# A change to a kernel

A Trainium2 kernel in Tile. Each change is traced through the code before it is run; then its result is given, and at the end why.

## The inputs

From the reference program:

~~~python
D_MODEL = 1024
BATCH = 1
SEQ = 256
DEPTH = 2
N_MIXERS = 2
A_CONFIGS = ((128, 1), (512, 4), (2048, 16))
A_GROUPS = len(A_CONFIGS)
A_HEADS = 16
A_HEAD_DIM = D_MODEL // A_HEADS
A_WIDTH = A_HEADS * A_HEAD_DIM
N_BUCKETS = 32
MAX_DISTANCE = 2048
B_HEADS = 4
B_DK = D_MODEL // 2 // B_HEADS
B_DV = D_MODEL // B_HEADS
B_QK = B_HEADS * B_DK
B_V = B_HEADS * B_DV
B_GATE_RANK = 16
B_TAU = 16.0
B_CHUNK = 64
B_IN = 2 * B_QK + B_V + B_GATE_RANK + B_V
D_FF = 2816
CONV_W = 3
EPS = 1e-6
NEG_INF = -1e30
N_A = (DEPTH + 1) // 2
N_B = DEPTH // 2
kernel_name = "hybrid_dilated_gla_convffn"
_drawn_inputs = setup_inputs
def setup_inputs(seed: int = 0) -> dict:
    key = jax.random.key(seed)
    ks = jax.random.split(key, 24)
    f32 = jnp.float32
    nrm = lambda k, shape, s: jax.random.normal(k, shape, f32) * s
    D = D_MODEL
    return {
        "x": nrm(ks[0], (BATCH, SEQ, D), 1.0),
        "c": nrm(ks[1], (BATCH, D), 1.0),
        "w_in_a": nrm(ks[2], (N_A, D, A_GROUPS * 3 * A_WIDTH), D ** -0.5),
        "w_out_a": nrm(ks[3], (N_A, A_WIDTH, D), A_WIDTH ** -0.5),
        "rel_bias": nrm(ks[4], (N_BUCKETS, A_GROUPS * A_HEADS), 0.5),
        "w_in_b": nrm(ks[5], (N_B, D, B_IN), D ** -0.5),
        "w_gate_b": nrm(ks[6], (N_B, B_GATE_RANK, B_QK), B_GATE_RANK ** -0.5),
        "b_gate_b": nrm(ks[7], (N_B, B_QK), 0.1),
        "gnorm_b": 1.0 + nrm(ks[8], (N_B, B_DV), 0.02),
        "w_out_b": nrm(ks[9], (N_B, B_V, D), B_V ** -0.5),
        "norm_mix": 1.0 + nrm(ks[10], (DEPTH, D), 0.02),
        "norm_ffn": 1.0 + nrm(ks[11], (DEPTH, D), 0.02),
        "w_ada": nrm(ks[12], (DEPTH, D, 6 * D), 0.5 * D ** -0.5),
        "b_ada": nrm(ks[13], (DEPTH, 6 * D), 0.02),
        "w_up": nrm(ks[14], (DEPTH, D, 2 * D_FF), D ** -0.5),
        "conv_w": nrm(ks[15], (DEPTH, CONV_W, 2 * D_FF), CONV_W ** -0.5),
        "conv_b": nrm(ks[16], (DEPTH, 2 * D_FF), 0.02),
        "w_down": nrm(ks[17], (DEPTH, D_FF, D), D_FF ** -0.5),
        "norm_final": 1.0 + nrm(ks[18], (D,), 0.02),
    }
def setup_inputs(seed=0):
    import zlib
    import numpy as np
    out = dict(_drawn_inputs(seed))
    spreads = {}
    factors = {'b_gate_b': 6.001,
     'gnorm_b': 8.0,
     'norm_mix': 6.756,
     'norm_ffn': 6.659,
     'conv_b': 6.834,
     'norm_final': 2.894}
    for name, (base, spread) in spreads.items():
        noise = np.random.default_rng([zlib.crc32(name.encode()), seed]).standard_normal(out[name].shape)
        drawn = base * np.exp(spread * noise) if base else spread * noise
        out[name] = __import__('jax').numpy.asarray(drawn.astype(out[name].dtype))
    for name, factor in factors.items():
        out[name] = (out[name] * factor).astype(out[name].dtype)
    return out
~~~

## The kernel

This version passes the check below.

~~~python
import math
from contextlib import ExitStack, contextmanager
import numpy as np
import concourse.bass as bass
import concourse.tile as tile
from concourse import mybir
from concourse.masks import make_identity
from concourse._compat import with_exitstack
F32 = mybir.dt.float32
EXP_LN = "natural_log_exp_and_others"
F32R = mybir.dt.float32r
U32 = mybir.dt.uint32
AF = mybir.ActivationFunctionType
ALU = mybir.AluOpType
P = 128
D = 1024
T = 256
KT = D // P
E = 64
NPAIR = 8
NG = 3
FF = 2816
NFF = FF // P
NH_B = 4
CH = 64
EPS = 1e-6
NEG = -1e30
CONFIGS = ((128, 1), (512, 4), (2048, 16))
N_BUCKETS = 32
MAX_DISTANCE = 2048
ROWS = ((0, 512), (2, 128), (1, 128))
NROW = 768
KEYS = T + 2 * CH
C_BADA = 0
C_NMIX = C_BADA + 96
C_NFFN = C_NMIX + 16
C_NFIN = C_NFFN + 16
C_BG = C_NFIN + 8
C_GN = C_BG + 4
C_CW = C_GN + 2
C_CB = C_CW + 2 * 3 * 44
C_END = C_CB + 2 * 44
ADA_ORDER = [x for kt in range(KT) for x in ((0, kt), (1, kt))]
ADA_ORDER += [(2, kt) for kt in range(KT)]
ADA_ORDER += [x for kt in range(KT) for x in ((3, kt), (4, kt))]
ADA_ORDER += [(5, kt) for kt in range(KT)]
@with_exitstack
def trunk(ctx: ExitStack, tc: tile.TileContext, I, out):
    nc = tc.nc
    PSUM = bass.MemoryType.PSUM
    const = ctx.enter_context(tc.tile_pool(name="const", bufs=1))
    state = ctx.enter_context(tc.tile_pool(name="state", bufs=1))
    wraw = ctx.enter_context(tc.tile_pool(name="wraw", bufs=4))
    wspl = ctx.enter_context(tc.tile_pool(name="wspl", bufs=3))
    tmp = ctx.enter_context(tc.tile_pool(name="tmp", bufs=3))
    psum = ctx.enter_context(tc.tile_pool(name="psum", bufs=2, space=PSUM))
    dram = ctx.enter_context(tc.tile_pool(name="dram", bufs=1, space=bass.MemoryType.DRAM))
    cycle = iter("pstpstst" * 1000)
    def bank(name="ps", tag=None):
        tag = tag or next(cycle)
        return psum.tile([P, 512], F32, tag=tag, name=name, bufs={"p": 2, "s": 3, "t": 3}[tag])
    mm = nc.tensor.matmul
    def exp_ln_after(last):
        with tc.issue_after(last.ins):
            nc.scalar.preload_act_table_set(EXP_LN)
    c_row = wspl.tile([P, 2048], F32, tag="whi", name="c_row")
    nc.sync.dma_start(c_row[:1, :D], I["c"])
    x_all = state.tile([P, KT, T], F32, name="x_all")
    x = [x_all[:, kt, :] for kt in range(KT)]
    for i in range(2):
        nc.sync.dma_start(x_all[:, 4 * i : 4 * i + 4, :], I["xT"][:, 4 * i : 4 * i + 4, :])
    small = const.tile([P, C_END], F32, name="small")
    nc.sync.dma_start(small[:, :C_CW], I["small"][:, :C_CW])
    def col(at):
        return small[:, at : at + 1]
    ones_d = const.tile([P, P], F32, name="ones_d")
    nc.vector.memset(ones_d, 1.0 / D)
    eps = const.tile([P, 1], F32, name="eps")
    nc.vector.memset(eps, EPS)
    ident = const.tile([P, P], F32, name="ident")
    make_identity(nc, ident)
    c_bc = const.tile([P, D], F32, name="c_bc")
    for n in range(2):
        ps = bank("cb", "t")
        mm(ps, ones_d[:1, :], c_row[:1, 512 * n : 512 * n + 512], start=True, stop=True)
        silu = nc.scalar.activation(c_bc[:, 512 * n : 512 * n + 512], ps, AF.Silu, scale=float(D))
    exp_ln_after(silu)
    mod = {}
    def ada_chunk(l, n, engines="vv"):
        raw = wraw.tile([P, 2048], F32, tag="raw", name="ada_raw")
        nc.sync.dma_start(raw, I["w_ada"][l, n])
        for s in range(2):
            piece, kt = ADA_ORDER[2 * n + s]
            dot = tmp.tile([P, 1], F32, tag="dot", name="dot", bufs=4)
            w = raw[:, D * s : D * s + D]
            if engines[s] == "v":
                nc.vector.tensor_tensor_reduce(
                    w, w, c_bc, op0=ALU.mult, op1=ALU.add, scale=1.0, scalar=0.0, accum_out=dot,
                )
            else:
                nc.gpsimd.tensor_tensor(w, w, c_bc, op=ALU.mult)
                nc.scalar.activation(w, w, AF.Identity, accum_out=dot)
            m = state.tile([P, 1], F32, tag=f"mod{l}{piece}{kt}", name="mod")
            b = col(C_BADA + 48 * l + 8 * piece + kt)
            if piece in (1, 4):
                g = col((C_NMIX if piece == 1 else C_NFFN) + 8 * l + kt)
                sc = tmp.tile([P, 1], F32, tag="sc", name="sc", bufs=4)
                nc.vector.tensor_scalar(sc, dot, b, 1.0, op0=ALU.add, op1=ALU.add)
                nc.vector.tensor_tensor(m, sc, g, op=ALU.mult)
            else:
                nc.vector.tensor_tensor(m, dot, b, op=ALU.add)
            mod[l, piece, kt] = m
    last_load = [None]
    def split(src, n, dmas=1):
        raw = wraw.tile([P, 2048], F32, tag="raw", name="raw")
        for i in range(dmas):
            c = slice(n * i // dmas, n * (i + 1) // dmas)
            last_load[0] = nc.sync.dma_start(raw[:, c], src[:, c])
        hi = wspl.tile([P, 2048], F32R, tag="whi", name="whi")
        lo = wspl.tile([P, 2048], F32R, tag="wlo", name="wlo")
        for i in range(0, n, n // 2):
            c = slice(i, i + n // 2)
            nc.scalar.copy(hi[:, c], raw[:, c])
        for i in range(0, n, n // 2):
            c = slice(i, i + n // 2)
            nc.vector.tensor_tensor(lo[:, c], raw[:, c], hi[:, c].bitcast(F32), op=ALU.subtract)
        return hi, lo
    def mm3(ps, a, b, start, stop):
        mm(ps, a[0], b[0], start=start, stop=False)
        mm(ps, a[0], b[1], start=False, stop=False)
        return mm(ps, a[1], b[0], start=False, stop=stop)
    def hpart(name, dt, n=KT):
        return [state.tile([P, T], dt, tag=f"{name}{k}", name=name) for k in range(n)]
    norm_ops = []
    def rstd_of(squares, n=D, tag=None):
        ps = bank("ms", tag)
        for i, sq in enumerate(squares):
            a = mm(ps[:, :T], ones_d, sq, start=(i == 0), stop=(i == len(squares) - 1))
        ln = tmp.tile([P, T], F32, tag="ln", name="ln", bufs=2)
        nc.scalar.activation(ln, ps[:, :T], AF.Ln, bias=eps[:, 0:1], scale=D / n)
        r = tmp.tile([P, T], F32, tag="rstd", name="rstd", bufs=2)
        norm_ops[:] = a, nc.scalar.activation(r, ln, AF.Exp, scale=-0.5)
        return r
    sums = {}
    def add_square(kt):
        sq = tmp.tile([P, T], F32, tag="sq", name="sq")
        i = nc.scalar.activation(sq, x[kt], AF.Square)
        part = 0 if kt < 3 else 1 if kt < 7 else 2
        if kt in (0, 3, 7):
            sums[part] = sq
        else:
            acc = tmp.tile([P, T], F32, tag="sqacc", name="sqacc")
            (nc.gpsimd if kt < 3 else nc.vector).tensor_tensor(acc, sums[part], sq, op=ALU.add)
            sums[part] = acc
        if kt < 6:
            squared[0] = i
    def shift(pool, columns):
        pad = pool.tile([P, columns], F32, tag=f"pad{len(pads)}", name="pad")
        pads.append(pad)
    pads = []
    shift(state, 16)
    h_hi, h_lo = hpart("hhi", F32R), hpart("hlo", F32R)
    shift(state, 16)
    def by_residue(ap):
        return ap.rearrange("p (i r) -> p r i", r=4)
    def in_order(ap):
        return ap.rearrange("p (r i) -> p i r", r=4)
    def grouped(ap):
        return ap.rearrange("p (r i) -> p r i", r=4)
    def as_tokens(ap):
        return ap.rearrange("p (i r) -> p i r", r=4)
    chain = {}
    squared = [None, None]
    @contextmanager
    def behind(*those):
        with ExitStack() as st:
            for i in those:
                st.enter_context(tc.issue_after(i.ins))
            yield
    def normed(l, sub, r, kt):
        xr = tmp.tile([P, T], F32, tag="xr", name="xr")
        a, sh = mod[l, 3 * sub + 1, kt], mod[l, 3 * sub, kt]
        nc.vector.scalar_tensor_tensor(xr, x[kt], a[:, 0:1], r, op0=ALU.mult, op1=ALU.mult)
        src, hi, lo = xr[:, :], h_hi[kt][:, :], h_lo[kt][:, :]
        if (l, sub) == (0, 0):
            src, hi, lo = by_residue(src), grouped(hi), grouped(lo)
        i = nc.scalar.activation(hi, src, AF.Identity, bias=sh[:, 0:1])
        j = nc.vector.scalar_tensor_tensor(
            lo, src, sh[:, 0:1], hi.bitcast(F32), op0=ALU.add, op1=ALU.subtract
        )
        chain[kt] = chain[7] = i, j
        return h_hi[kt], h_lo[kt]
    def keep_warm(n):
        ps = bank("warm")
        for i in range(n):
            mm(ps[:, :P], ones_d, ones_d, start=True, stop=True)
    def all_normed(l, sub):
        r = rstd_of([sums[0], sums[1], sums[2]])
        with behind(norm_ops[0]):
            keep_warm(6)
        return [normed(l, sub, r, kt) for kt in range(KT)]
    def residual(l, sub, kt, ps):
        g = mod[l, 3 * sub + 2, kt]
        i = nc.vector.scalar_tensor_tensor(x[kt], ps, g[:, 0:1], x[kt], op0=ALU.mult, op1=ALU.add)
        if kt < 6:
            squared[1] = i
    def parts(w, at, n=P):
        return w[0][:, at : at + n], w[1][:, at : at + n]
    tab = const.tile([33, 48], F32, name="tab")
    nc.sync.dma_start(tab[:32, :], I["rel_bias"])
    nc.vector.memset(tab[32:33, :], 1.0)
    oh = wspl.tile([P, 2048], F32, tag="whi", name="oh")
    nc.sync.dma_start(oh[:33, :NROW], I["onehot"])
    rows_d = dram.tile([16, NROW], F32, name="rows_d")
    at_pool = tc.tile_pool(name="att", bufs=2)
    att = at_pool.__enter__()
    rows = att.tile([16, NROW], F32, tag="pt", name="rows")
    def load_bias(u):
        b = att.tile([P, KEYS + 3], F32, tag="bias", name="bias")
        r = rows_d[:, :]
        for hh in range(2):
            own, at = slice(CH * hh, CH * hh + CH), r.offset + (2 * u + hh) * NROW
            nc.sync.dma_start(b[own, 2 * CH :], bass.AP(r.tensor, at, [[4, CH], [1, T + 3]]))
            nc.sync.dma_start(b[own, 0 : 2 * CH].rearrange("p (g x) -> p g x", g=2),
                              bass.AP(r.tensor, at + 512, [[1, CH], [P, 2], [1, CH]]))
        return b[:, :]
    sq = wspl.tile([P, 2048], F32, tag="wlo", name="sq").rearrange("p (k t) -> p k t", k=KT)
    nc.vector.tensor_tensor(sq[:, 0:4, :], x_all[:, 0:4, :], x_all[:, 0:4, :], op=ALU.mult)
    nc.scalar.activation(sq[:, 4:8, :], x_all[:, 4:8, :], AF.Square)
    for n in (4, 2, 1):
        nc.vector.tensor_tensor(sq[:, 0:n, :], sq[:, 0:n, :], sq[:, n : 2 * n, :], op=ALU.add)
    r = rstd_of([sq[:, 0, :]])
    w0, h = [], []
    for kt in range(KT):
        ada_chunk(0, kt)
        h.append(normed(0, 0, r, kt))
        w0.append(split(I["w0"][kt], 15 * P, dmas=1 if kt else 2))
    with behind(*norm_ops):
        at = 0
        for g, n in ROWS:
            ps = bank("rows", "s")
            c = slice(at, at + n)
            mm(ps[:16, :n], tab[:, 16 * g : 16 * g + 16], oh[:33, c], start=True, stop=True)
            nc.scalar.copy(rows[:, c], ps[:16, :n])
            at += n
    with tc.issue_after(last_load[0].ins):
        nc.sync.dma_start(rows_d, rows)
        nc.sync.dma_start(small[:, C_CW:], I["small"][:, C_CW:])
    o_hi, o_lo = [], []
    rest = [(0, n) for n in range(8, 24)] + [(1, n) for n in range(24)]
    def next_ada():
        if rest:
            ada_chunk(*rest.pop(0))
    def attend(u, q, k, v, bias):
        m = tmp.tile([P, 16], F32, tag="m", name="m")
        prob = [att.tile([P, KEYS + 3], F32, tag="prob", name="prob", bufs=6) for _ in range(4)]
        pt = att.tile([P, 4, KEYS], F32, tag="pt", name="pt")
        heads = [slice(E * hh, E * hh + E) for hh in range(2)]
        def shared(s, r):
            n = T + r + r % 2
            for i, (a, b) in enumerate(((0, 0), (1, 0), (0, 1))):
                mm(s[:, 0:n], q[0][a][:, r].rearrange("p a b -> p (a b)"), k[0][b][:, 0:n], start=(i == 0), stop=(i == 2))
        def dilated(s, r):
            own = slice(CH * r, CH * r + CH)
            for g in (1, 2):
                at = T + r + CH * (g - 1)
                for e in heads:
                    mm(s[e, at : at + CH], q[g][e, own], k[g][e, own], start=True, stop=True)
        for h in range(2):
            s = [bank("s", "s") for _ in range(2)]
            shared(s[0], 2 * h)
            dilated(s[0], 2 * h)
            shared(s[1], 2 * h + 1)
            dilated(s[1], 2 * h + 1)
            for i in range(2):
                r = 2 * h + i
                back = bass.AP(bias.tensor, bias.offset + KEYS - 1 + r, [bias.ap[0], [-1, KEYS + r]])
                nc.vector.tensor_tensor_reduce(
                    prob[r][:, 0 : KEYS + r], s[i][:, 0 : KEYS + r], back,
                    op0=ALU.add, op1=ALU.max, scale=1.0, scalar=-3e38, accum_out=m[:, r : r + 1],
                )
        for h in range(2):
            rs = slice(2 * h, 2 * h + 2)
            nc.vector.tensor_scalar(m[:, 4:8][:, rs], m[:, 0:4][:, rs], -1.0, None, op0=ALU.mult)
            for r in (2 * h, 2 * h + 1):
                c = prob[r][:, 0 : KEYS + r]
                nc.scalar.activation(c, c, AF.Exp, bias=m[:, 4 + r : 5 + r], accum_out=m[:, 8 + r : 9 + r])
            nc.vector.reciprocal(m[:, 12:16][:, rs], m[:, 8:12][:, rs])
            for r in (2 * h, 2 * h + 1):
                f = m[:, 12 + r : 13 + r]
                pn = att.tile([P, KEYS], F32, tag="pn", name="pn", bufs=3)
                nc.vector.tensor_scalar(grouped(pn[:, 0:T]), by_residue(prob[r][:, 0:T]), f, None, op0=ALU.mult)
                nc.vector.tensor_scalar(pn[:, T:KEYS], prob[r][:, T + r : KEYS + r], f, None, op0=ALU.mult)
                t = bank("t", "t")
                for j in range(3):
                    c = slice(P * j, P * j + P)
                    nc.tensor.transpose(t[:, c], pn[:, c], ident)
                (nc.vector.tensor_copy if r % 2 else nc.scalar.copy)(pt[:, r, :], t[:, 0:KEYS])
        po = bank("po", "t")
        for n in range(2):
            for hh, e in enumerate(heads):
                mm(grouped(po[e, :T]), v[n][:, e], pt[:, :, P * n + E * hh : P * n + E * hh + E], start=(n == 0), stop=False)
        for r in range(4):
            for hh, e in enumerate(heads):
                at = P * (r % 2) + P + E * hh
                mm(po[e, CH * r : CH * r + CH], v[r // 2][:, at : at + E],
                   pt[:, r, T + E * hh : T + E * hh + E], start=False, stop=(r == 3))
        hi = att.tile([P, T], F32R, tag=f"ohi{u}", name="ohi", bufs=1)
        lo = att.tile([P, T], F32R, tag=f"olo{u}", name="olo", bufs=1)
        src, hv, lv = in_order(po[:, :T]), as_tokens(hi), as_tokens(lo)
        nc.scalar.copy(hv, src)
        nc.vector.tensor_tensor(lv, src, hv.bitcast(F32), op=ALU.subtract)
        o_hi.append(hi)
        o_lo.append(lo)
    def evacuate(q, k, g, pq, pk):
        if g:
            nc.scalar.mul(q[g], pq, 0.125)
            return nc.vector.tensor_copy(k[g], pk)
        qh, ql = q[0]
        for hh in range(2):
            own = slice(E * hh, E * hh + E)
            nc.scalar.mul(qh[own, :, hh, :], grouped(pq[own]), 0.125)
            nc.vector.scalar_tensor_tensor(ql[own, :, hh, :], grouped(pq[own]), 0.125, qh[own, :, hh, :].bitcast(F32),
                                           op0=ALU.mult, op1=ALU.subtract)
        pk = in_order(pk)
        kh, kl = (as_tokens(z[:, 0:T]) for z in k[0])
        nc.scalar.copy(kh, pk)
        return nc.vector.tensor_tensor(kl, pk, kh.bitcast(F32), op=ALU.subtract)
    def by_group(v, pv, n):
        copy = (nc.scalar.copy, nc.vector.tensor_copy)[n]
        top, low = slice(0, CH), slice(CH, P)
        copy(v[top, 0 : 2 * P], pv[top, 0 : 2 * P])
        copy(v[low, :].rearrange("p (g x) -> p g x", g=3)[:, ::2, :], pv[low, 0 : 3 * P].rearrange("p (g x) -> p g x", g=3)[:, ::2, :])
        nc.scalar.copy(v[low, P : 2 * P], pv[top, 2 * P : 3 * P])
        nc.scalar.copy(v[top, 2 * P : 3 * P], pv[low, P : 2 * P])
    q_pair = [[att.tile([P, 4, 2, CH], F32R, tag=f"q0{i}{j}", name="q", bufs=1) for j in range(2)] for i in range(2)]
    for z in q_pair[0] + q_pair[1]:
        nc.gpsimd.memset(z.bitcast(F32), 0.0)
    for u in range(NPAIR):
        with tc.issue_after(last_load[0].ins):
            bias = load_bias(u)
        q = [q_pair[u % 2]]
        k = [[att.tile([P, T + 4], F32R, tag=f"k0{i}", name="k") for i in range(2)]]
        for z in k[0]:
            nc.gpsimd.memset(z[:, T:].bitcast(F32), 0.0)
        for g in (1, 2):
            q.append(att.tile([P, T], F32, tag=f"q{g}", name="q"))
            k.append(att.tile([P, T], F32, tag=f"k{g}", name="k"))
        v = [att.tile([P, NG * P], F32, tag=f"v{t}", name="v") for t in range(2)]
        if u == 0:
            b0 = [bank("pqk", tg) for tg in "ssspp"]
            pqk = [b[:, T * i : T * i + T] for b in b0[:3] for i in range(2)]
            pv = b0[3:]
            b1 = [bank("pqk", "t") for _ in range(3)]
            pqk1 = [b[:, T * i : T * i + T] for b in b1 for i in range(2)]
            for kt in range(KT):
                s, e = kt == 0, kt == KT - 1
                for i in range(2 * NG):
                    mm3(pqk[i][:, :T], parts(w0[kt], P * i), h[kt], s and i % 2 == 0, e and i % 2 == 1)
                wv = parts(w0[kt], 6 * P, NG * P)
                for t in range(2):
                    ht = [y[:, P * t : P * t + P] for y in h[kt]]
                    mm3(pv[t][:, : NG * P], ht, wv, s, e)
                for i in range(2 * NG):
                    mm3(pqk1[i], parts(w0[kt], 9 * P + P * i), h[kt], s and i % 2 == 0, e and i % 2 == 1)
        if u < 2:
            for g in range(NG):
                evacuate(q, k, g, (pqk, pqk1)[u][2 * g], (pqk, pqk1)[u][2 * g + 1])
        else:
            for g in range(NG):
                w = split(I["wqk"][u - 2, g], 2048)
                pqk = bank("pqk", "p")
                pq, pk = pqk[:, :T], pqk[:, T:]
                for kt in range(KT):
                    s, e = kt == 0, kt == KT - 1
                    mm3(pq[:, :T], parts(w, 2 * P * kt), h[kt], s, False)
                    mm3(pk[:, :T], parts(w, 2 * P * kt + P), h[kt], False, e)
                with behind(evacuate(q, k, g, pq, pk)):
                    next_ada()
        if u > 0:
            pv = [bank("pv", "p") for _ in range(2)]
            for half in range(2):
                with behind(*chain[7]):
                    w = split(I["wv"][u - 1, half], 1536)
                for k4 in range(4):
                    kt = 4 * half + k4
                    wv = parts(w, 384 * k4, 384)
                    for t in range(2):
                        ht = [y[:, P * t : P * t + P] for y in h[kt]]
                        mm3(pv[t][:, :384], ht, wv, kt == 0, kt == KT - 1)
        for n in range(2):
            by_group(v[n], pv[n], n)
        attend(u, q, k, v, bias)
        if u == 1:
            for n in range(2):
                next_ada()
    o = list(zip(o_hi, o_lo))
    def project(src, o, l, sub):
        ends = []
        for n in range(4):
            w = split(src[n], 2048)
            ps = [bank("py", "ppst"[n])] * 2
            if n == 3:
                ps[1] = bank("py", "s")
            order = [(kt, i) for kt in range(KT) for i in range(2)]
            if n == 3:
                order.sort(key=lambda x: x[1])
            for kt, i in order:
                with behind(*(ends[n - 2 :][:1] if (n, kt) == (2, 2) else ())):
                    e = mm3(ps[i][:, T * i : T * i + T], parts(w, 2 * P * kt + P * i), o[kt],
                            kt == 0 and (n == 3 or i == 0), kt == KT - 1 and (n == 3 or i == 1))
            ends.append(e)
            for i in range(2):
                residual(l, sub, 2 * n + i, ps[i][:, T * i : T * i + T])
                add_square(2 * n + i)
    project(I["w_out_a"], o, 0, 0)
    at_pool.__exit__(None, None, None)
    def ffn(l):
        h = all_normed(l, 1)
        with tc.tile_pool(name=f"ffn{l}", bufs=2) as pool:
            g_hi = [pool.tile([P, T], F32R, tag=f"ghi{i}", name="ghi", bufs=1) for i in range(NFF)]
            g_lo = [pool.tile([P, T], F32R, tag=f"glo{i}", name="glo", bufs=1) for i in range(NFF)]
            for i in range(NFF):
                with behind(*(squared[:1], chain[3], chain[7])[min(i, 2)]):
                    w = split(I["w_up"][l, i], 2048)
                pab = bank("pab")
                pu = [pab[:, :T], pab[:, T:]]
                for kt in range(KT):
                    for s in range(2):
                        mm3(pu[s][:, :T], parts(w, 2 * P * kt + P * s), h[kt], kt == 0 and s == 0, kt == KT - 1 and s == 1)
                ab = []
                for s in range(2):
                    f = i + NFF * s
                    cw = [col(C_CW + 132 * l + 44 * j + f) for j in range(3)]
                    r = pool.tile([P, T], F32, tag=f"r{s}", name="r")
                    u = pu[s]
                    nc.scalar.activation(r, u[:, :T], AF.Identity, scale=cw[2], bias=col(C_CB + 44 * l + f))
                    nc.vector.scalar_tensor_tensor(r[:, 1:T], u[:, 0 : T - 1], cw[1], r[:, 1:T],
                                                   op0=ALU.mult, op1=ALU.add)
                    nc.vector.scalar_tensor_tensor(r[:, 2:T], u[:, 0 : T - 2], cw[0], r[:, 2:T],
                                                   op0=ALU.mult, op1=ALU.add)
                    ab.append(r)
                sa = pool.tile([P, T], F32, tag="sa", name="sa")
                silu = nc.scalar.activation(sa, ab[0], AF.Silu)
                g32 = pool.tile([P, T], F32, tag="g32", name="g32")
                nc.vector.tensor_tensor(g32, sa, ab[1], op=ALU.mult)
                nc.scalar.copy(g_hi[i], g32)
                nc.vector.tensor_tensor(g_lo[i], g32, g_hi[i].bitcast(F32), op=ALU.subtract)
                if i % (3, 5)[l] == 2 and i < 20:
                    with behind(*chain[7]):
                        next_ada()
            exp_ln_after(silu)
            for f2 in range(0, KT, 2):
                pd = [bank("pd") for _ in range(2)]
                for half, f in ((0, 0), (0, 1), (1, 0), (1, 1)):
                    w = split(I["w_down"][l, f2 + f, half], 11 * P)
                    for j in range(11):
                        i = 11 * half + j
                        mm3(pd[f][:, :T], parts(w, P * j), (g_hi[i], g_lo[i]), i == 0, i == NFF - 1)
                for f in range(2):
                    residual(l, 1, f2 + f, pd[f][:, :T])
                    add_square(f2 + f)
                    if l == 1 and f2 + f < KT - 1:
                        nc.scalar.mul(x[f2 + f], x[f2 + f], col(C_NFIN + f2 + f))
                    if l == 0 and f2 < 6:
                        next_ada()
    ffn(0)
    gl_pool = tc.tile_pool(name="gla", bufs=1)
    gla = gl_pool.__enter__()
    def gt(shape, name, dt=F32, bufs=1, tag=None):
        return gla.tile(shape, dt, tag=tag or name, name=name, bufs=bufs)
    nbg = gt([P, NH_B], "nbg")
    nc.vector.tensor_scalar(nbg, small[:, C_BG : C_BG + 4], -1.0, None, op0=ALU.mult)
    keep = gt([P, NH_B * T], "keep", tag="D")
    nc.gpsimd.memset(keep, 1.0)
    nc.gpsimd.memset(keep.rearrange("p (n c) -> p n c", c=CH)[:, :, 0:1], 0.0)
    h = all_normed(1, 0)
    causal = gt([P, 2, P], "causal")
    nc.sync.dma_start(causal, I["causal"])
    w_g = gt([16, 512], "w_g")
    nc.sync.dma_start(w_g, I["w_gate"])
    glr_copy = []
    def log_gates():
        with behind(*chain[5]):
            w_gl = split(I["w_glr"], 7 * 16 + P)
        ps = bank("glr", "t")
        for kt in range(KT):
            mm3(ps[:, :T], parts(w_gl, 16 * kt), h[kt], kt == 0, kt == KT - 1)
        glr = gt([16, T], "glr")
        glr_copy.append(nc.vector.tensor_copy(glr, ps[:16, :T]))
        nz = gt([P, NH_B * T], "nz", tag="A")
        for hd in range(NH_B):
            ps = bank("z", "sttt"[hd])
            mm(ps[:, :T], w_g[:, P * hd : P * hd + P], glr, start=True, stop=True)
            nc.scalar.activation(nz[:, T * hd : T * hd + T], ps[:, :T], AF.Identity,
                                 scale=-1.0, bias=nbg[:, hd : hd + 1])
        ea = gt([P, NH_B * T], "ea", tag="B")
        nc.scalar.activation(ea, nz, AF.Abs)
        nc.scalar.activation(ea, ea, AF.Exp, scale=-1.0)
        nc.scalar.activation(ea, ea, AF.Ln, bias=1.0)
        sp = gt([P, NH_B * T], "sp", tag="C")
        nc.vector.scalar_tensor_tensor(sp, nz, 0.0, ea, op0=ALU.max, op1=ALU.add)
        cs = gt([P, NH_B * T], "cs")
        nc.vector.tensor_tensor_scan(cs, keep, sp, 0.0, op0=ALU.mult, op1=ALU.add)
        cs3 = cs.rearrange("p (n c) -> p n c", c=CH)
        last = cs3[:, :, CH - 1 : CH]
        e_q, e_k, e_d = (gt([P, NH_B * T], n, tag=t) for n, t in (("e_q", "A"), ("e_k", "B"), ("e_d", "D")))
        nc.scalar.activation(e_q, cs, AF.Exp, scale=-1.0 / 16)
        nc.scalar.activation(e_k, cs, AF.Exp, scale=1.0 / 16)
        dl = gt([P, NH_B * T], "dl", tag="C")
        nc.vector.tensor_tensor(dl.rearrange("p (n c) -> p n c", c=CH), cs3,
                                last.to_broadcast([P, NH_B * 4, CH]), op=ALU.subtract)
        nc.scalar.activation(e_d, dl, AF.Exp, scale=1.0 / 16)
        dec = gt([P, NH_B * 4], "dec")
        nc.scalar.activation(dec, last.rearrange("p n c -> p (n c)"), AF.Exp, scale=-1.0 / 16)
        return e_q, e_k, e_d, dec
    pv = [[bank("pv", tg) for _ in range(2)] for tg in "ps"]
    for n in range(4):
        with behind(*(squared, chain[5], chain[7], glr_copy)[n]):
            w = split(I["w_v_b"][n], 2048)
            if n > 1:
                next_ada()
        for i in range(2):
            kt = 2 * n + i
            for t in range(2):
                ht = [y[:, P * t : P * t + P] for y in h[kt]]
                for s in range(2):
                    mm3(pv[t][s], ht, parts(w, D * i + 512 * s, 512), kt == 0, kt == KT - 1)
        if n == 1:
            e_q, e_k, e_d, dec = log_gates()
    v = [gt([P, D], f"v{t}") for t in range(2)]
    for t in range(2):
        nc.scalar.copy(v[t][:, 0:512], pv[t][0])
        nc.vector.tensor_copy(v[t][:, 512:D], pv[t][1])
    shift(gla, 8)
    o_n = []
    def states(hd):
        w = split(I["w_qk_b"][hd], 2048)
        pqk = bank("pqk", "p")
        pq, pk = pqk[:, :T], pqk[:, T:]
        for kt in range(KT):
            mm3(pq, parts(w, 2 * P * kt), h[kt], kt == 0, False)
            mm3(pk, parts(w, 2 * P * kt + P), h[kt], False, kt == KT - 1)
        c = slice(T * hd, T * hd + T)
        q_t, k_t, k_d = (gt([P, T], nm, bufs=2) for nm in ("q_t", "k_t", "k_d"))
        nc.vector.tensor_tensor(k_d, pk, e_d[:, c], op=ALU.mult)
        nc.vector.scalar_tensor_tensor(q_t, pq, P ** -0.5, e_q[:, c], op0=ALU.mult, op1=ALU.mult)
        nc.vector.tensor_tensor(k_t, pk, e_k[:, c], op=ALU.mult)
        ps = bank("kdt", "t")
        kd = gt([P, T], "kdT", bufs=2)
        for t in range(2):
            c = slice(P * t, P * t + P)
            nc.tensor.transpose(ps[:, c], k_d[:, c], ident)
        nc.scalar.copy(kd, ps[:, :T])
        pa = bank("a", "s")
        for t in range(2):
            c = slice(P * t, P * t + P)
            mm(pa[:, c], k_t[:, c], q_t[:, c], start=True, stop=True)
        a_t = gt([P, 2, P], "a_t", bufs=2)
        nc.gpsimd.memset(a_t, 0.0)
        nc.vector.copy_predicated(a_t, causal.bitcast(U32), pa[:, :T].rearrange("p (a b) -> p a b", a=2))
        vh = slice(T * hd, T * hd + T)
        st = []
        kv = bank("kv", "t")
        for n in range(3):
            t, r = n // 2, slice(CH * (n % 2), CH * (n % 2) + CH)
            d = (kv[:, :T], ps[:, T:], kv[:, T:])[n]
            mm(d, kd[r, P * t : P * t + P], v[t][r, vh], start=True, stop=True)
        for n in range(3):
            d = (kv[:, :T], ps[:, T:], kv[:, T:])[n]
            s = gt([P, T], f"st{n}", bufs=2)
            if n == 0:
                nc.scalar.copy(s, d)
            else:
                nc.vector.scalar_tensor_tensor(s, st[-1], dec[:, 4 * hd + n : 4 * hd + n + 1], d,
                                               op0=ALU.mult, op1=ALU.add)
            st.append(s)
        return q_t, a_t, st
    def output(hd, q_t, a_t, st):
        po = bank("o", "s")
        for et in range(2):
            ev = slice(T * hd + P * et, T * hd + P * et + P)
            for t in range(2):
                d = po[:, T * et + P * t : T * et + P * t + P]
                mm(d, v[t][:, ev], a_t[:, t, :], start=True, stop=False)
                for n in range(2 * t, 2 * t + 2):
                    if n:
                        mm(po[:, T * et + CH * n : T * et + CH * n + CH],
                           st[n - 1][:, P * et : P * et + P], q_t[:, CH * n : CH * n + CH],
                           start=False, stop=(n % 2 == 1))
        sq = gt([P, 2 * T], "osq", bufs=1)
        nc.scalar.activation(sq, po, AF.Square)
        acc = gt([P, T], "oacc", bufs=1)
        nc.vector.tensor_tensor(acc, sq[:, 0:T], sq[:, T : 2 * T], op=ALU.add)
        rr = rstd_of([acc], 256, "s")
        on = gt([P, 2, T], f"on{hd}")
        for et in range(2):
            nc.vector.scalar_tensor_tensor(on[:, et, :], po[:, T * et : T * et + T], col(C_GN + et), rr,
                                           op0=ALU.mult, op1=ALU.mult)
        o_n.append(on)
    r_g = []
    def gate(n):
        w = split(I["w_r_b"][n], 2048)
        pr = bank("pr", "p")
        for kt in range(KT):
            for s in range(2):
                mm3(pr[:, T * s : T * s + T], parts(w, 2 * P * kt + P * s), h[kt],
                    kt == 0 and s == 0, kt == KT - 1 and s == 1)
        if n % 2 == 0:
            r_g.append(gt([P, 4, T], "r4", tag=("C", "cs")[n // 2]))
        nc.scalar.copy(r_g[-1][:, 2 * (n % 2) : 2 * (n % 2) + 2, :], pr.rearrange("p (a b) -> p a b", a=2))
    s0 = states(0)
    s1 = states(1)
    output(0, *s0)
    s2 = states(2)
    output(1, *s1)
    s3 = states(3)
    output(2, *s2)
    gate(0)
    next_ada()
    output(3, *s3)
    for n in range(1, 4):
        gate(n)
        if n < 2:
            next_ada()
    o = []
    for n in range(4):
        r = r_g[n // 2][:, 2 * (n % 2) : 2 * (n % 2) + 2, :]
        with behind(*norm_ops):
            silu = nc.scalar.activation(r, r, AF.Silu)
        for et in range(2):
            i = 2 * n + et
            on = o_n[n][:, et, :]
            nc.vector.tensor_tensor(on, on, r[:, et, :], op=ALU.mult)
            hi, lo = gt([P, T], f"ohi{i}", F32R), gt([P, T], f"olo{i}", F32R)
            last_hi = nc.scalar.copy(hi, on)
            nc.vector.tensor_tensor(lo, on, hi.bitcast(F32), op=ALU.subtract)
            o.append((hi, lo))
    exp_ln_after(last_hi)
    project(I["w_out_b"], o, 1, 0)
    gl_pool.__exit__(None, None, None)
    ffn(1)
    r = rstd_of([sums[0], sums[1], sums[2]])
    for kt in range(2):
        nc.gpsimd.tensor_tensor(x[kt], x[kt], r, op=ALU.mult)
    for kt in range(2, KT - 1):
        nc.vector.tensor_tensor(x[kt], x[kt], r, op=ALU.mult)
    nc.vector.scalar_tensor_tensor(x[7], x[7], col(C_NFIN + 7), r, op0=ALU.mult, op1=ALU.mult)
    for eng, a, b in ((nc.sync, 2, 4), (nc.scalar, 0, 2), (nc.sync, 4, 6), (nc.sync, 6, 8)):
        eng.dma_start(out[a:b].rearrange("k p t -> p k t"), x_all[:, a:b, :])
def _bias_onehot():
    oh = np.zeros((33, NROW), np.float32)
    exact = N_BUCKETS // 2
    at = 0
    for g, size in ROWS:
        window, dilation = CONFIGS[g]
        dist = np.arange(512) - 255 if g == 0 else 4 * (np.arange(P) - 63)
        n = np.maximum(dist, exact).astype(np.float32)
        large = exact + (
            np.log(n / np.float32(exact)) / np.float32(math.log(MAX_DISTANCE / exact)) * np.float32(N_BUCKETS - exact)
        ).astype(np.int32)
        bucket = np.where(dist < exact, dist, np.minimum(large, N_BUCKETS - 1))
        ok = (dist >= 0) & (dist <= window) & (dist % dilation == 0) & (dist < T)
        for j in range(size):
            oh[bucket[j] if ok[j] else 32, at + j] = 1.0 if ok[j] else NEG
        at += size
    return oh
def _laid_out(a):
    A = {}
    def vec(v):
        return v.reshape(-1, P).T
    A["c"] = a["c"]
    A["small"] = np.concatenate(
        [vec(a[n]) for n in ("b_ada", "norm_mix", "norm_ffn", "norm_final", "b_gate_b", "gnorm_b", "conv_w", "conv_b")],
        axis=1,
    )
    A["xT"] = a["x"][0].T.reshape(KT, P, T).transpose(1, 0, 2)
    wa = a["w_ada"].reshape(2, D, 6, KT, P)
    wa = np.stack([wa[:, :, p, k, :] for p, k in ADA_ORDER], axis=1)
    A["w_ada"] = wa.reshape(2, 24, 2, D, P).transpose(0, 1, 4, 2, 3).reshape(2, 24, P, 2 * D)
    A["rel_bias"] = a["rel_bias"]
    A["onehot"] = _bias_onehot()
    w = a["w_in_a"][0].reshape(KT, P, NG, 3, NPAIR, P)
    qk = w[:, :, :, 0:2]
    A["w0"] = np.concatenate(
        [
            qk[:, :, :, :, 0].reshape(KT, P, 6 * P),
            w[:, :, :, 2, 0].reshape(KT, P, 3 * P),
            qk[:, :, :, :, 1].reshape(KT, P, 6 * P),
        ],
        axis=2,
    )
    A["wqk"] = qk[:, :, :, :, 2:].transpose(4, 2, 1, 0, 3, 5).reshape(6, NG, P, 2048)
    A["wv"] = w[:, :, :, 2, 1:].reshape(2, 4, P, NG, 7, P).transpose(4, 0, 2, 1, 3, 5).reshape(7, 2, P, 1536)
    def pairs(w):
        n = w.shape[1] // 256
        return w.reshape(KT, P, n, 256).transpose(2, 1, 0, 3).reshape(n, P, 2048)
    A["w_out_a"] = pairs(a["w_out_a"][0])
    A["w_out_b"] = pairs(a["w_out_b"][0])
    wu = a["w_up"].reshape(2, KT, P, 2, NFF, P)
    A["w_up"] = wu.transpose(0, 4, 2, 1, 3, 5).reshape(2, NFF, P, 2048)
    wd = a["w_down"].reshape(2, 2, 11, P, KT, P)
    A["w_down"] = wd.transpose(0, 4, 1, 3, 2, 5).reshape(2, KT, 2, P, 11 * P)
    wb = a["w_in_b"][0]
    A["w_qk_b"] = wb[:, 0:1024].reshape(KT, P, 2, NH_B, P).transpose(3, 1, 0, 2, 4).reshape(NH_B, P, 2048)
    A["w_v_b"] = wb[:, 1024:2048].reshape(4, 2, P, D).transpose(0, 2, 1, 3).reshape(4, P, 2 * D)
    A["w_glr"] = wb[:, 2048:2064].reshape(KT, P, 16).transpose(1, 0, 2).reshape(P, KT * 16)
    A["w_glr"] = np.pad(A["w_glr"], ((0, 0), (0, P - 16)))
    A["w_r_b"] = pairs(wb[:, 2064:])
    A["w_gate"] = a["w_gate_b"][0]
    s, t = np.arange(P)[:, None], np.arange(P)[None, :]
    A["causal"] = np.stack([(s // CH == t // CH) & (s <= t)] * 2, axis=1).astype(np.float32)
    return {k: np.ascontiguousarray(v) for k, v in A.items()}
def build(arrays):
    import concourse.bacc as bacc
    nc = bacc.Bacc("TRN2", target_bir_lowering=False, num_devices=1)
    I = {
        k: nc.dram_tensor(f"in_{k}", v.shape, mybir.dt.from_np(v.dtype), kind="ExternalInput").ap()
        for k, v in arrays.items()
    }
    out = nc.dram_tensor("out_y", (KT, P, T), F32, kind="ExternalOutput").ap()
    with tile.TileContext(nc, schedule_with_timeline_sim=True) as tc:
        trunk(tc, I, out)
    return nc
def kernel(**inputs):
    from concourse.bass_utils import run_bass_kernel_spmd
    arrays = _laid_out({k: np.asarray(v) for k, v in inputs.items()})
    nc = build(arrays)
    r = run_bass_kernel_spmd(nc, [{f"in_{k}": v for k, v in arrays.items()}], core_ids=[0])
    y = r.results[0]["out_y"]
    return np.ascontiguousarray(y.reshape(D, T).T.reshape(1, T, D))
~~~

## The check

Each version is built for the chip and then run in the instruction-level simulator with its race detector on. The run must end, and the outputs must be finite and agree with the reference within bounds. A version can fail by a data race, a semaphore race, a deadlock, NaN or inf, wrong values, a read of memory that it has not written, or a refusal by the build. The simulator fills memory that was never written with NaN and refuses most reads of bytes that still belong to an earlier tile. Tile gives a tile its slot at its first write; tiles of one tag take their slots in the order in which the code first writes them, while other ready work may be reordered; a deadlock over slots is found when the kernel is built.

## Change 1, to the kernel above

~~~diff
--- before.py
+++ after.py
@@ -130,7 +130,7 @@
         mm(ps, a[0], b[1], start=False, stop=False)
         return mm(ps, a[1], b[0], start=False, stop=stop)
     def hpart(name, dt, n=KT):
-        return [state.tile([P, T], dt, tag=f"{name}{k}", name=name) for k in range(n)]
+        return [state.tile([P, T + 32], dt, tag=f"{name}{k}", name=name) for k in range(n)]
     norm_ops = []
     def rstd_of(squares, n=D, tag=None):
         ps = bank("ms", tag)
@@ -181,7 +181,7 @@
         xr = tmp.tile([P, T], F32, tag="xr", name="xr")
         a, sh = mod[l, 3 * sub + 1, kt], mod[l, 3 * sub, kt]
         nc.vector.scalar_tensor_tensor(xr, x[kt], a[:, 0:1], r, op0=ALU.mult, op1=ALU.mult)
-        src, hi, lo = xr[:, :], h_hi[kt][:, :], h_lo[kt][:, :]
+        src, hi, lo = xr[:, :], h_hi[kt][:, 0:T], h_lo[kt][:, 0:T]
         if (l, sub) == (0, 0):
             src, hi, lo = by_residue(src), grouped(hi), grouped(lo)
         i = nc.scalar.activation(hi, src, AF.Identity, bias=sh[:, 0:1])
@@ -189,16 +189,46 @@
             lo, src, sh[:, 0:1], hi.bitcast(F32), op0=ALU.add, op1=ALU.subtract
         )
         chain[kt] = chain[7] = i, j
-        return h_hi[kt], h_lo[kt]
-    def keep_warm(n):
-        ps = bank("warm")
-        for i in range(n):
-            mm(ps[:, :P], ones_d, ones_d, start=True, stop=True)
-    def all_normed(l, sub):
-        r = rstd_of([sums[0], sums[1], sums[2]])
+        return h_hi[kt][:, 0:T], h_lo[kt][:, 0:T]
+    TS = T + 2
+    for z in h_hi + h_lo:
+        nc.gpsimd.memset(z[:, T:].bitcast(F32), 0.0)
+    early, scaled = {}, {}
+    def shift_columns(l, sub):
+        for kt in range(KT):
+            hi, lo = (z[kt][:, T : T + 1] for z in (h_hi, h_lo))
+            nc.scalar.copy(hi, mod[l, 3 * sub, kt])
+            nc.vector.tensor_tensor(lo, mod[l, 3 * sub, kt], hi.bitcast(F32), op=ALU.subtract)
+    def scale(l, sub, kt):
+        a, hi, lo = mod[l, 3 * sub + 1, kt], h_hi[kt][:, 0:T], h_lo[kt][:, 0:T]
+        i = nc.scalar.activation(hi, x[kt], AF.Identity, scale=a[:, 0:1])
+        j = nc.vector.scalar_tensor_tensor(lo, x[kt], a[:, 0:1], hi.bitcast(F32), op0=ALU.mult, op1=ALU.subtract)
+        scaled[kt] = i, j
+    def load_early(kt, first, second):
+        if kt == 5:
+            with behind(*scaled[3]):
+                early[0] = split(first, 2048)
+        if kt == 6:
+            with behind(*scaled[6]):
+                early[1] = split(second, 2048)
+    def all_normed(l, sub, tag):
+        ps = [bank("early", tag) for _ in range(2)]
+        def products(tiles):
+            for kt in tiles:
+                for s in range(2):
+                    mm3(ps[s][:, 0:TS], parts(early[0], 2 * P * kt + P * s), (h_hi[kt][:, 0:TS], h_lo[kt][:, 0:TS]),
+                        kt == 0, kt == KT - 1)
+        products(range(2))
+        r = rstd_of([sums[0], sums[1], sums[2]], tag="t" if tag == "p" else "s")
         with behind(norm_ops[0]):
-            keep_warm(6)
-        return [normed(l, sub, r, kt) for kt in range(KT)]
+            products(range(2, KT))
+        def whole(s, out):
+            dot = tmp.tile([P, 1], F32, tag="dot", name="dot", bufs=4)
+            nc.scalar.copy(dot, ps[s][:, T : T + 1])
+            nc.vector.tensor_tensor(out, ps[s][:, 0:T], r, op=ALU.mult)
+            nc.scalar.activation(out, out, AF.Identity, bias=dot[:, 0:1])
+            return out
+        return [normed(l, sub, r, kt) for kt in range(KT)], whole
     def residual(l, sub, kt, ps):
         g = mod[l, 3 * sub + 2, kt]
         i = nc.vector.scalar_tensor_tensor(x[kt], ps, g[:, 0:1], x[kt], op0=ALU.mult, op1=ALU.add)
@@ -397,6 +427,7 @@
     o = list(zip(o_hi, o_lo))
     def project(src, o, l, sub):
         ends = []
+        shift_columns(l, 1)
         for n in range(4):
             w = split(src[n], 2048)
             ps = [bank("py", "ppst"[n])] * 2
@@ -410,22 +441,33 @@
                     e = mm3(ps[i][:, T * i : T * i + T], parts(w, 2 * P * kt + P * i), o[kt],
                             kt == 0 and (n == 3 or i == 0), kt == KT - 1 and (n == 3 or i == 1))
             ends.append(e)
+            if n == 3:
+                load_early(5, I["w_up"][l, 0], I["w_up"][l, 1])
             for i in range(2):
                 residual(l, sub, 2 * n + i, ps[i][:, T * i : T * i + T])
                 add_square(2 * n + i)
+                scale(l, 1, 2 * n + i)
+                if n == 3:
+                    load_early(6 + i, I["w_up"][l, 0], I["w_up"][l, 1])
     project(I["w_out_a"], o, 0, 0)
     at_pool.__exit__(None, None, None)
     def ffn(l):
-        h = all_normed(l, 1)
+        h, whole = all_normed(l, 1, "p")
         with tc.tile_pool(name=f"ffn{l}", bufs=2) as pool:
             g_hi = [pool.tile([P, T], F32R, tag=f"ghi{i}", name="ghi", bufs=1) for i in range(NFF)]
             g_lo = [pool.tile([P, T], F32R, tag=f"glo{i}", name="glo", bufs=1) for i in range(NFF)]
             for i in range(NFF):
-                with behind(*(squared[:1], chain[3], chain[7])[min(i, 2)]):
-                    w = split(I["w_up"][l, i], 2048)
-                pab = bank("pab")
-                pu = [pab[:, :T], pab[:, T:]]
-                for kt in range(KT):
+                w = early.get(i)
+                if i > 1:
+                    with behind(*chain[7]):
+                        w = split(I["w_up"][l, i], 2048)
+                if i == 0:
+                    with behind(*chain[7]):
+                        pu = [whole(s, pool.tile([P, T], F32, tag="u", name="u")) for s in range(2)]
+                else:
+                    pab = bank("pab")
+                    pu = [pab[:, :T], pab[:, T:]]
+                for kt in range(KT if i else 0):
                     for s in range(2):
                         mm3(pu[s][:, :T], parts(w, 2 * P * kt + P * s), h[kt], kt == 0 and s == 0, kt == KT - 1 and s == 1)
                 ab = []
@@ -450,6 +492,8 @@
                     with behind(*chain[7]):
                         next_ada()
             exp_ln_after(silu)
+            if l == 0:
+                shift_columns(1, 0)
             for f2 in range(0, KT, 2):
                 pd = [bank("pd") for _ in range(2)]
                 for half, f in ((0, 0), (0, 1), (1, 0), (1, 1)):
@@ -457,13 +501,19 @@
                     for j in range(11):
                         i = 11 * half + j
                         mm3(pd[f][:, :T], parts(w, P * j), (g_hi[i], g_lo[i]), i == 0, i == NFF - 1)
+                if (l, f2) == (0, 6):
+                    load_early(5, I["w_r_b"][0], I["w_v_b"][0])
                 for f in range(2):
                     residual(l, 1, f2 + f, pd[f][:, :T])
                     add_square(f2 + f)
                     if l == 1 and f2 + f < KT - 1:
                         nc.scalar.mul(x[f2 + f], x[f2 + f], col(C_NFIN + f2 + f))
-                    if l == 0 and f2 < 6:
-                        next_ada()
+                    if l == 0:
+                        scale(1, 0, f2 + f)
+                        if f2 < 6:
+                            next_ada()
+                        else:
+                            load_early(f2 + f, I["w_r_b"][0], I["w_v_b"][0])
     ffn(0)
     gl_pool = tc.tile_pool(name="gla", bufs=1)
     gla = gl_pool.__enter__()
@@ -474,7 +524,7 @@
     keep = gt([P, NH_B * T], "keep", tag="D")
     nc.gpsimd.memset(keep, 1.0)
     nc.gpsimd.memset(keep.rearrange("p (n c) -> p n c", c=CH)[:, :, 0:1], 0.0)
-    h = all_normed(1, 0)
+    h, whole = all_normed(1, 0, "t")
     causal = gt([P, 2, P], "causal")
     nc.sync.dma_start(causal, I["causal"])
     w_g = gt([16, 512], "w_g")
@@ -516,10 +566,17 @@
         return e_q, e_k, e_d, dec
     pv = [[bank("pv", tg) for _ in range(2)] for tg in "ps"]
     for n in range(4):
-        with behind(*(squared, chain[5], chain[7], glr_copy)[n]):
-            w = split(I["w_v_b"][n], 2048)
-            if n > 1:
-                next_ada()
+        if n == 0:
+            w = early[1]
+            with behind(*chain[7]):
+                r_g = [gt([P, 2, T], "r2")]
+                for s in range(2):
+                    whole(s, r_g[0][:, s, :])
+        else:
+            with behind(*((), chain[5], chain[7], glr_copy)[n]):
+                w = split(I["w_v_b"][n], 2048)
+                if n > 1:
+                    next_ada()
         for i in range(2):
             kt = 2 * n + i
             for t in range(2):
@@ -598,7 +655,6 @@
             nc.vector.scalar_tensor_tensor(on[:, et, :], po[:, T * et : T * et + T], col(C_GN + et), rr,
                                            op0=ALU.mult, op1=ALU.mult)
         o_n.append(on)
-    r_g = []
     def gate(n):
         w = split(I["w_r_b"][n], 2048)
         pr = bank("pr", "p")
@@ -606,9 +662,10 @@
             for s in range(2):
                 mm3(pr[:, T * s : T * s + T], parts(w, 2 * P * kt + P * s), h[kt],
                     kt == 0 and s == 0, kt == KT - 1 and s == 1)
-        if n % 2 == 0:
-            r_g.append(gt([P, 4, T], "r4", tag=("C", "cs")[n // 2]))
-        nc.scalar.copy(r_g[-1][:, 2 * (n % 2) : 2 * (n % 2) + 2, :], pr.rearrange("p (a b) -> p a b", a=2))
+        if n < 3:
+            r4 = gt([P, 4, T], "r4", tag=("C", "cs")[n - 1])
+            r_g[n:] = [r4[:, 2 * i : 2 * i + 2, :] for i in range(2)]
+        nc.scalar.copy(r_g[n], pr.rearrange("p (a b) -> p a b", a=2))
     s0 = states(0)
     s1 = states(1)
     output(0, *s0)
@@ -616,16 +673,16 @@
     output(1, *s1)
     s3 = states(3)
     output(2, *s2)
-    gate(0)
+    gate(1)
     next_ada()
     output(3, *s3)
-    for n in range(1, 4):
+    for n in range(2, 4):
         gate(n)
-        if n < 2:
+        if n < 3:
             next_ada()
     o = []
     for n in range(4):
-        r = r_g[n // 2][:, 2 * (n % 2) : 2 * (n % 2) + 2, :]
+        r = r_g[n]
         with behind(*norm_ops):
             silu = nc.scalar.activation(r, r, AF.Silu)
         for et in range(2):
~~~

### Trace

1. Hunks in the diff's order.
 - `hpart`: the 16 `hhi`/`hlo` tiles in `state` grow from T to T+32 columns.
 - `normed`: uses and returns `[:, 0:T]` slices.
 - New: memset of columns T.., `TS = 258`, `shift_columns`, `scale`, `load_early`, dicts `early` and `scaled`. `keep_warm` is removed. `all_normed` gains a tag, two `early` banks, products on unnormalised h, and `whole`.
 - `project`: `shift_columns(l, 1)`, `scale`, `load_early` with `w_up` chunks 0 and 1.
 - `ffn`: i=0 takes `whole` results in new tag `u`; i=1 takes `early[1]`; later i split as before.
 - End of `ffn(0)`: `shift_columns(1, 0)`, `scale(1, 0, ..)`, `load_early` with `w_r_b[0]` and `w_v_b[0]`.
 - Mixer B: `all_normed(1, 0, "t")`, `r2` tile, gate 0 from `whole`; gates 1 to 3 with new `r4` indexing; `next_ada` calls moved.

2. Algebra. `normed` gives h = x·a·r + sh, with a and sh per partition (feature) and r per token, equal on every partition because `ones_d` fills the mean on all of them. `scale` puts x·a in columns 0..255; `shift_columns` puts sh in column 256. The product's columns 0..255 are Wᵀ(x·a) and column 256 is Wᵀsh. `whole` computes `ps[s][:, 0:T] * r`, then adds `dot` as a bias per output row. That equals Wᵀh. The hi/lo split keeps three terms, as elsewhere. Is r right for each site? The squares come from `add_square` on the same updated x. The values agree.

3. Column coverage. `mm3(ps[s][:, 0:TS], ...)` reads columns 0..257 of both parts. Who writes 257? `nc.gpsimd.memset(z[:, T:].bitcast(F32), 0.0)` writes 256..287 of all 16 tiles. `normed` never writes past 255. Column 256 is rewritten by `shift_columns` before each of the three uses: (0,1) in the first `project`, (1,0) in `ffn(0)`, (1,1) in the second. Nothing is read unwritten. The output is 258 fp32 = 1032 bytes, within one 2 KiB bank, which satisfies the Trainium skill's PSUM rule of one matmul output per bank. Column count 258 is even, like the `n = T + r + r % 2` widths.

4. Is `mod` present when the new reads happen? `ADA_ORDER` puts pieces 0,1 in chunks 0..7, 2 in 8..11, 3,4 in 12..19, 5 in 20..23. Before the first project: chunks (0,0..7), then 2 calls at u=1 and 3 at each of u=2..7, 20 in all: (0,8..23) and (1,0..3). So `mod[0,3..4]` exist. `ffn(0)` calls at i=2,5,8,11,14,17 give (1,4..9), so `shift_columns(1, 0)` and `scale(1, 0, ..)` have chunks 0..7. The f2=0,2,4 calls give (1,10..15). Mixer B: n=2,3 give 16,17; after `gate(1)` gives 18; in `for n in range(2, 4)` with `n < 3` gives 19. `shift_columns(1, 1)` needs piece 3 up to kt 7, chunk 19: present, just. `ffn(1)` calls at i=2,7,12,17 give 20..23, needed for `mod[1,5]`. No KeyError.

5. Overwriting h. `scale(0,1,kt)` writes h while the attention projections read it. All those matmuls stand earlier in the code, and Tile tracks write-after-read. In `ffn(0)`, `scale(1,0,..)` follows the up-projection matmuls. In the second project, `scale(1,1,..)` follows all uses by `states`, `gate` and v. In `all_normed`, `products` stand before `normed`, whose writes to 0:T wait for those reads. `scale` reads x after `residual`; the `C_NFIN` multiply is only for l=1, where that branch does not scale. Ordered.

6. Banks. First `all_normed(.., "p")`: both p banks, with rstd in t. The earlier p users are `py` 0 and 1, freed by residuals. Each `early` bank holds one group: start at kt=0 only, stop at kt=7, no second `first_mm` in it. Does `behind(norm_ops[0])` close a cycle? It puts products 2..7 behind the rstd matmul, which needs `sums` and a free bank for `ms`, not the products. In the FFN the p banks are released by `whole` at i=0 before any cycled `pab`. In mixer B: two t banks for early, s for rstd; `pv` takes p,p,s,s; `whole` at n=0 frees t before `log_gates` asks for `glr` and `z`, with one s left for "sttt". Every holder named here is freed by code earlier than the next claimant.

7. Weight slots (`whi`, `wlo`, 3 each). In project: n=0,1,2,3, `early[0]`, `early[1]` in first-write order. `early[0]` reuses n=1's slot and `early[1]` n=2's. Both are freed by matmuls that do not depend on them. `early[1]` is behind `scaled[6]`, set just before the call: `scale(l, 1, 6)` then `load_early(6, ..)`. `early[0]` is behind `scaled[3]`, set in n=1. In `ffn` i=2 takes n=3's slot and i=3 takes `early[0]`'s, freed by the products. In `ffn(0)` at f2=6, `load_early(5, ..)` uses `scaled[3]` of f2=2 and slots of completed `w_down` pieces. A cycle would need `scaled[6]` to depend on a later load; it depends on `residual` of earlier weights. No cycle.

8. Edges on `whole`: `behind(*chain[7])` places its ScalarE/VectorE work after `normed(7)`, which waits on products only. `normed` does not need `whole`. The `dot` tag (4) and `rstd` tag (2) have their next claimants later in the code.

9. Weight layouts. `w_up[l,0]` is [P, kt, 2, P], and `w_r_b[0]` from `pairs` is [P, kt, 256]; both match `2 * P * kt + P * s`. `early[1]` is `w_up[l,1]`, taken by `early.get(1)`; in mixer B it is `w_v_b[0]`, read at `D * i + 512 * s`. Second project resets both before `ffn(1)`. Correct.

10. `r_g`. Length 1 after n=0. `gate(1)`: tag C, `r_g[1:]` becomes two slices. `gate(2)`: tag cs, `r_g[2:]` replaced by two, so r_g[2], r_g[3] are cs. `gate(3)` copies into r_g[3]. The upper half of the C tile is written by no line and read by none. `dl` (C) and `cs` had their last reads in `log_gates`. Sound.

11. Operands. `whole` reads PSUM with ScalarE and VectorE, one PSUM input each; the output `u` or `r2` is SBUF fp32. The conv then reads `u` from SBUF, both inputs starting at partition 0. In the new code GpSimd only memsets SBUF. The same-bank ScalarE and VectorE reads are serialised by Tile's bank tracking. Legal.

12. Space, in bytes per partition, each tile rounded to 32. state: 8192 + 96·32 + 128 + 16·1152 = 29824. const: 1984+512+32+512+4096+192 = 7328. wraw 32768, wspl 49152, tmp 13760. Base 132832. Attention pool: 12288+3136+9408+4608+16384+8192+4224+8192+6144 = 72576, giving 205408. FFN pool: 55296, giving 188128.

13. Mixer B pool: five 4096 tags 20480; nbg 32, causal 1024, w_g 2048, glr 1024, dec 64, v 8192, pad 32, q_t/k_t/k_d 6144, kdT 2048, a_t 2048, st 6144, osq 2048, oacc 1024, on 8192, ohi/olo 16384, r2 2048: 78976. Total 211808. The Trainium skill puts usable space at about 208 KiB, so roughly 1,000 bytes remain. It fits, though narrowly; a few small builder constants would still fit.

14. Weighing. No access found lacks a writer or an order, the groups own their banks, and the ada counts meet the new reads exactly. The riskiest new access is the read of column 257 with the shift column, closed by the memset of `z[:, T:]` and `shift_columns`. The remaining doubt is the narrow space margin in mixer B. The forecast is that the kernel builds and agrees with the reference.

Verdict before the run: it passes the check (chance of passing: 85 in 100).

### Result

The version passed the check.

## Why change 1 passed

A near version deadlocked:

~~~text
DeadlockException: Deadlock detected!
Tile ms_7654 (needed by I-7655, InstMatmult from kernel.py::138) is waiting for a slot of tag 'p' of pool 'psum' (bufs=2); all of that tag's slots are held by early_7640, early_7641.
Tile raw_8087 (needed by I-8088, InstDMACopy from kernel.py::118) is waiting for a slot of tag 'raw' (without tag= or offset=, a tile's tag is its name) of pool 'wraw' (bufs=4); all of that tag's slots are held by ada_raw_7935, raw_7864, raw_7945, raw_8016.
If the tiles on a line above must be live at the same time, raise bufs= for their tag or give some of them another tag.
  line 779, in kernel: nc = build(arrays)
[cut]
~~~

From that version to this one:

~~~diff
--- before.py
+++ after.py
@@ -206,6 +206,6 @@
         scaled[kt] = i, j
     def load_early(kt, first, second):
-        if kt == 4:
-            with behind(*scaled[2]):
+        if kt == 5:
+            with behind(*scaled[3]):
                 early[0] = split(first, 2048)
         if kt == 6:
@@ -220,5 +220,5 @@
                         kt == 0, kt == KT - 1)
         products(range(2))
-        r = rstd_of([sums[0], sums[1], sums[2]])
+        r = rstd_of([sums[0], sums[1], sums[2]], tag="t" if tag == "p" else "s")
         with behind(norm_ops[0]):
             products(range(2, KT))
@@ -442,9 +442,12 @@
                             kt == 0 and (n == 3 or i == 0), kt == KT - 1 and (n == 3 or i == 1))
             ends.append(e)
+            if n == 3:
+                load_early(5, I["w_up"][l, 0], I["w_up"][l, 1])
             for i in range(2):
                 residual(l, sub, 2 * n + i, ps[i][:, T * i : T * i + T])
                 add_square(2 * n + i)
                 scale(l, 1, 2 * n + i)
-                load_early(2 * n + i, I["w_up"][l, 0], I["w_up"][l, 1])
+                if n == 3:
+                    load_early(6 + i, I["w_up"][l, 0], I["w_up"][l, 1])
     project(I["w_out_a"], o, 0, 0)
     at_pool.__exit__(None, None, None)
@@ -499,4 +502,6 @@
                         i = 11 * half + j
                         mm3(pd[f][:, :T], parts(w, P * j), (g_hi[i], g_lo[i]), i == 0, i == NFF - 1)
+                if (l, f2) == (0, 6):
+                    load_early(5, I["w_r_b"][0], I["w_v_b"][0])
                 for f in range(2):
                     residual(l, 1, f2 + f, pd[f][:, :T])
@@ -506,7 +511,8 @@
                     if l == 0:
                         scale(1, 0, f2 + f)
-                        load_early(f2 + f, I["w_r_b"][0], I["w_v_b"][0])
                         if f2 < 6:
                             next_ada()
+                        else:
+                            load_early(f2 + f, I["w_r_b"][0], I["w_v_b"][0])
     ffn(0)
     gl_pool = tc.tile_pool(name="gla", bufs=1)
~~~

The riskiest point is inside `all_normed`. Both `early` banks, of the tag passed in, stay live from `products(range(2))` until `whole` reads them. `whole` multiplies by `r`, and `r` comes from the `ms` bank that `rstd_of` claims in between. If `ms` needs a slot of the tag that the two `early` tiles fill, neither can move. Tag `p` has two slots, so `all_normed(l, 1, "p")` fills it.

The near version called `rstd_of([sums[0], sums[1], sums[2]])` without a tag, so `bank` took `next(cycle)`. The message shows that this gave `p`: `ms_7654` waits while `early_7640, early_7641` hold both slots. The later code that frees them needs `r`. The `raw_8087` line is likely downstream, with weight loads backing up behind stalled matmuls.

This version passes `tag="t" if tag == "p" else "s"`, so `ms` never shares the tag of `early`. In the mixer call `early` takes two of the three `t` banks and `ms` takes `s`. The old `keep_warm` form held no bank across `rstd_of` that needed `r`, so the cycled tag was harmless there. The deciding rule, that a first write needs a free slot of its tag, comes from the message and the stated check. The near version gave no program, so nothing reached a chip.

The trace in hindsight. The forecast was right. Step 6 decided it: `early` in `p`, "with rstd in t", and in mixer B "s for rstd". It did not spell out that `whole` needs `r`, which makes the separate tag essential. Step 8 is false in "which waits on products only": `normed` also multiplies by `r`, so it waits on the rstd chain through the `ms` bank as well. The ada counts in step 4 and the sums in steps 12 and 13 recount the same: 205408, 188128 and 211808, with roughly 1,000 bytes left. The pass settles the space doubt of step 14 for this build.

To carry over. When a change keeps PSUM tiles open across a computation whose result is needed to release them, check which tag every bank claimed in between gets, above all one drawn from a cycling default, against the slots already held.
